# A change to a kernel

A Trainium2 kernel in raw Bass. Each change is traced through the code before it is run; then its result is given, and at the end why.

## The inputs

From the reference program:

~~~python
D_MODEL = 1024
BATCH = 1
SEQ = 256
DEPTH = 2
N_MIXERS = 2
SSM_EXPAND = 2
SSM_D_INNER = SSM_EXPAND * D_MODEL
SSM_HEADDIM = 64
SSM_N_HEADS = SSM_D_INNER // SSM_HEADDIM
SSM_N_GROUPS = 8
SSM_HEADS_PER_GROUP = SSM_N_HEADS // SSM_N_GROUPS
SSM_D_STATE = 128
SSM_CONV_K = 4
SSM_CHUNK = 128
SSM_CONV_DIM = SSM_D_INNER + 2 * SSM_N_GROUPS * SSM_D_STATE
SSM_IN_DIM = SSM_D_INNER + SSM_CONV_DIM + SSM_N_HEADS
ATTN_HEAD_DIM = 64
ATTN_N_HEADS = D_MODEL // (2 * ATTN_HEAD_DIM)
ATTN_V_DIM = 2 * ATTN_HEAD_DIM
ATTN_QKV_DIM = 3 * D_MODEL
ROT_DIM = ATTN_HEAD_DIM // 4
ROPE_THETA = 500000.0
Q_BLOCK = 128
MOE_GROUPS = 4
MOE_EXPERTS_PER_GROUP = 8
MOE_N_EXPERTS = MOE_GROUPS * MOE_EXPERTS_PER_GROUP
MOE_TOP_K = 2
MOE_D_FF = 512
MOE_BLOCK = 128
DEEPNORM_ALPHA = (2 * DEPTH) ** 0.25
DEEPNORM_BETA = (8 * DEPTH) ** -0.25
NORM_EPS = 1e-5
N_SSM_LAYERS = (DEPTH + N_MIXERS - 1) // N_MIXERS
N_ATTN_LAYERS = DEPTH // N_MIXERS
N_META = 16
EXPAND = 2
BLOCK = 128
def setup_inputs(seed=0):
    out = dict(first_inputs(seed))
    for name, value in second_inputs(seed + 1).items():
        if name != "x":
            out[name + "_2"] = value
    return out
def setup_inputs(seed=0):
    import zlib
    import numpy as np
    out = dict(_drawn_inputs(seed))
    spreads = {}
    factors = {'ssm_d': 5.437,
     'ssm_norm_w': 3.256,
     'attn_lam_k2': 3.53,
     'attn_subln_w': 5.825,
     'norm_g_2': 6.636,
     'mla_g_q_lat_2': 8.0,
     'mla_g_kv_lat_2': 8.0,
     'mla_g_qn_2': 8.0,
     'mla_g_kn_2': 8.0,
     'swa_g_qn_2': 8.0,
     'swa_g_kn_2': 8.0,
     'swa_sink_2': 8.0,
     'lru_b_a_2': 64.0,
     'lru_b_x_2': 63.924,
     'lru_conv_b_2': 8.0}
    for name, (base, spread) in spreads.items():
        noise = np.random.default_rng([zlib.crc32(name.encode()), seed]).standard_normal(out[name].shape)
        drawn = base * np.exp(spread * noise) if base else spread * noise
        out[name] = jnp.asarray(drawn.astype(out[name].dtype))
    for name, factor in factors.items():
        out[name] = (out[name] * factor).astype(out[name].dtype)
    return out
~~~

## The kernel

This version passes the check below. Parts that the changes do not touch are left out, as marked.

~~~python
import itertools
import math
from contextlib import ExitStack
import numpy as np
import concourse.bass as bass
from concourse import mybir
ALU = mybir.AluOpType
ACT = mybir.ActivationFunctionType
AXX = mybir.AxisListType.X
F32 = mybir.dt.float32
BF16 = mybir.dt.bfloat16
I32 = mybir.dt.int32
# ... lines 13 to 39 left out
    def __init__(self, sem, keys, after=None):
        self.sem, self.keys, self.raised, self.after = sem, list(keys), 0, after
# ... lines 42 to 46 left out
    def up(self, *key):
        assert self.keys[self.raised] == key, (self.keys[self.raised], key)
        assert not self.after or self.after.raised == len(self.after.keys)
        self.raised += 1
        return self.sem, 1
# ... lines 52 to 56 left out
    def up(self):
        self.n += 1
        return self.sem, 1
class Banks:
    def __init__(self, banks):
        self.banks, self.i, self.gone, self.at = list(banks), 0, {}, {}
    def take(self, key, gone):
        b = self.banks[self.i % len(self.banks)]
        self.i += 1
        before, self.gone[id(b)], self.at[key] = self.gone.get(id(b)), gone, b
        return b, before
# ... lines 68 to 76 left out
        self.gone[id(b)] = gone
# ... lines 78 to 81 left out
def bc(ap, axis, n):
    a = ap.unsqueeze(axis)
    s = list(a.shape)
    s[axis] = n
    return a.broadcast_to(s)
def area(t, at, shape):
    n = int(np.prod(shape))
    ap = t[:, at:at + n]
    if len(shape) == 2:
        ap = ap.rearrange("p (a b) -> p a b", a=shape[0])
    elif len(shape) == 3:
        ap = ap.rearrange("p (a b c) -> p a b c", a=shape[0], b=shape[1])
    elif len(shape) == 4:
        ap = ap.rearrange("p (a b c d) -> p a b c d", a=shape[0], b=shape[1], c=shape[2])
    return ap
# ... lines 97 to 105 left out
def build(nc, A, out):
    ctx = ExitStack()
    with ctx:
# ... lines 109 to 114 left out
        def then(before, *ranges):
            return Sig(before.sem, each(*ranges), before)
        ps = [ctx.enter_context(nc.psum_tensor(f"ps{i}", [128, 512], F32)) for i in range(8)]
        ring_t = sb("ring", [128, NSLOT, 4096])
        acum_rows = nc.dram_tensor("acum_rows", (32, 256), F32, kind="Internal").ap()
        cF = sb("cF", [128, 3, 128])
        ident, triu, triS = cF[:, 0, :], cF[:, 1, :], cF[:, 2, :]
# ... lines 122 to 124 left out
        ones = sb("ones", [128, 128])
# ... lines 126 to 133 left out
        xT, hm = xl[:, 0:3072].rearrange("p (k t) -> p k t", k=8), xl[:, 3072:4096]
# ... lines 135 to 138 left out
        work = sb("work", [128, 7680])
# ... lines 140 to 146 left out
        def hrows(t):
            return h[:, t, :] if t < 2 else hm
        def kview(k, n, n0=0, w=None):
            return lambda v: v[:, 0:k * n].rearrange("p (k n) -> p k n", k=k)[:, :, n0:n0 + (w or n)]
        def src(w, r0, r1, c0, c1):
            return w[r0:r1, c0:c1].rearrange("(k p) n -> p k n", p=128)
        def project(e, bout, lhs, rhs, ks, start=True, stop=True):
            ks = list(ks)
            for k in ks:
                i = e.matmul(bout, lhs(k), rhs(k), start=start and k == ks[0], stop=stop and k == ks[-1])
            return i
# ... lines 158 to 163 left out
        NORMS = [(s, t) for s in ("m0", "f0", "m1", "f1") for t in range(2)]
# ... lines 165 to 167 left out
        ln_out = Sig(sem("ln_out"), [k + (i,) for k in NORMS for i in range(2)])
# ... lines 169 to 173 left out
        dtA_in, acum_mm, dte_d, expa_e = (sig(n, range(1)) for n in ("dtA_in", "acum_mm", "dte_d", "expa_e"))
# ... lines 175 to 181 left out
        mm_S, S0_in = sig("mm_S", G8), sig("S0_in", G8)
# ... lines 183 to 209 left out
        sc_mm, sc_max, sc_exp = sig("sc_mm", H8, range(2)), sig("sc_max", H8), sig("sc_exp", H8, range(2))
# ... lines 211 to 214 left out
        spl_abs, spl_ln = then(dt_abs, range(1)), then(dt_ln, range(1))
        ZR = [(0, 2), (0, 0), (0, 1), (1, 2), (1, 0), (1, 1)]
        z_sq, z_var, z_rs = Sig(y_sq.sem, ZR, y_sq), Sig(y_var.sem, ZR, y_var), Sig(sem("z_rs"), ZR)
        mz_in, mzT_in = then(ygT_in, range(1)), then(cs_in, range(1))
        mx_in = then(mzT_in, range(1))
        z_in = Sig(y_norm.sem, ZR[1:], y_norm)
        z_mm = Sig(tr_y.sem, [k + (n,) for k in ZR for n in range(2 if k[0] or k[1] < 2 else 1)], tr_y)
        zT_in = Sig(gated.sem, [k + (n,) for k in ZR[1:] for n in range(2)], gated)
        lat_mm = Sig(out_mm.sem, each((2, 0, 1), range(2)), out_mm)
        lat_in, lat_m = then(mz_in, range(2), range(2)), then(off_in, (1, 0))
        kp_in, hm_zero = then(dtA_in, range(1)), then(sl_rs, range(1))
        cleared = then(hm_zero, range(1))
# ... lines 227 to 233 stand in the diff
        pk_in = Sig(sem("pk_in"), [k for k in pq_in.keys if k[0] < 5])
        pq_m, pk_m, kp_u = then(dte_d, range(4, 8)), then(e_sub, (4,)), sig("kp_u", range(4))
        NR = [(0, 0), (1, 0)] + [x for u in range(1, 8) for x in ([(0, u), (1, u)] if u <= 4 else [(0, u)])]
        nr_sq, nr_var, nr_rs, nr_in = (Sig(sem(n), NR) for n in ("nr_sq", "nr_var", "nr_rs", "nr_in"))
        TU = [(i, u, j) for i, u in NR for j in range(3 if u < 4 else 2)]
        tu_mm, tu_in = Sig(sem("tu_mm"), TU), Sig(sem("tu_in"), TU)
        es_mm = Sig(mm_seg.sem, [(u, j, t) for u in U8 for j in range(2) for t in range(2 if j else 3)], mm_seg)
        es_exp = then(nega_e, U8, range(2), range(3))
# ... lines 242 to 245 left out
        ev_mm, ev_in, mv_in = sig("ev_mm", U8, range(2)), sig("ev_in", U8, range(2)), then(acT_in, range(1, 4))
# ... lines 247 to 258 left out
        class Ring:
# ... lines 260 to 272 left out
            def view(self, *key):
                s = self.chunks[key][0]
                return xl[:, :] if s == NSLOT else ring_t[:, s, :]
# ... lines 276 to 280 left out
        ring = Ring()
# ... lines 282 to 358 left out
        gx, hx, hTx = area(big, 2048, (512,)), area(big, 2560, (512,)), area(big, 3072, (4, 128))
# ... lines 360 to 364 left out
        m = Arena(work, 7680)
# ... lines 366 to 368 left out
        oT = area(big, 0, (8, 256))
        qT = [area(big, 2048, (4, 256)), area(big, 3072, (4, 256))]
        kT = [area(ring_t[:, NSLOT - 1, :], i * 1024, (4, 256)) for i in range(2)]
        m = Arena(small, 704)
        m(32)
        zss, zrs = m(3, 2), m(4)
        s2 = [m(3, 2), m(3, 2)]
# ... lines 376 to 381 stand in the diff
        lat, junk = area(work, m.at, (3, 704)), area(work, m.at + 2112, (384,))
        sqb_q, uq = m(3, 2, 192), m(3, 2, 64)
        es, pt = [m(3, 272), m(3, 272)], [m(3, 272), m(3, 272)]
        RQ, RK = m(3, 2, 64), m(3, 2, 64)
        tail = ring_t[:, NSLOT - 2:NSLOT, :].rearrange("p s n -> p (s n)")
# ... lines 387 to 392 left out
        yT = area(big, 0, (16, 272))
        rt = lnb[:, :, :].rearrange("p a b -> p (a b)")
        squares = [sqb_q, area(rt, 576, (3, 2, 192))]
        cM, sM = area(rt, 0, (3, 32)), area(rt, 96, (3, 32))
        cS, sS = area(rt, 192, (3, 64)), area(rt, 384, (3, 64))
        m = Arena(work, 7680)
# ... lines 399 to 404 left out
        gate_b, up_b, th_b, row_b = ps[0], ps[1], ps[1], ps[2:4]
        def swt_b(p):
            return ps[0] if p else ps[1]
        macc = [[ps[4], ps[5]], [ps[6], ps[7]]]
        oacc = [[ps[2], ps[3]], [ps[7], ps[5]]]
        ab, eb, ob = Banks(ps), Banks(ps), Banks(ps)
        def tensor_warm(e, bank, n):
            for i in range(n):
                e.matmul(bank[:, :], identb, negU.rearrange("p a b -> p (a b)"), start=True, stop=True)
# ... lines 414 to 418 left out
        def tensor_in(e, g, part):
            i = g % 2
            wv = kview(8, 512)(ring.view("w", g))
# ... lines 422 to 443 left out
        def tensor_scan(e, g, part):
# ... lines 445 to 461 left out
            elif part == 1:
# ... lines 463 to 475 left out
                e.matmul(ps[6][:, 0:256], Bl, xde, start=True, stop=True).then_inc(*mm_S.up(g))
# ... lines 477 to 494 left out
        def tensor_out(e, k0, t, n):
# ... lines 496 to 503 left out
            wv = kview(8, 512)(ring.view("wo", k0, n))
            project(e, oacc[t][n][:, :], lambda k: ygT[:, k, t * 128:(t + 1) * 128], lambda k: wv[:, k - k0, :],
                    range(k0, k0 + 8), start=k0 == 0, stop=k0 == 8).then_inc(*out_mm.up(k0, t, n))
        def tensor_router(e, l, bank, turn, idle):
# ... lines 508 to 510 left out
            for t in range(2):
# ... lines 512 to 515 left out
                for n in range(2):
                    e.wait_ge(*ln_out(s, t, n))
# ... lines 518 to 529 left out
        def tensor_ranks(e, l, bank, counts, idle):
# ... lines 531 to 537 left out
            e.matmul(counts[:, 0:32], ones[:, :], mk[:, 1, :], start=False, stop=True).then_inc(*cnt_mm.up(l))
# ... lines 539 to 708 left out
        def tensor_qkv(e, hg, w, t, ks=range(8)):
# ... lines 710 to 715 left out
            wv = kview(8, 512)(ring.view("qkv", hg, w))
# ... lines 717 to 786 left out
        def tensor_attn_out(e, half, t, n):
# ... lines 788 to 794 left out
            wv = kview(4, 1024)(ring.view("ao", half))[:, :, n * 512:(n + 1) * 512]
# ... lines 796 to 801 left out
        def tensor_attention(e):
            for t in range(2):
                if t == 0:
                    tensor_warm(e, row_b[0], 12)
                for n in range(2):
                    e.wait_ge(*ln_out("f0", t, n))
# ... lines 808 to 814 left out
            e.matmul(ps[7][:, 0:2], ones[:, :], lp, start=True, stop=True).then_inc(*lam_mm.up(0))
# ... lines 816 to 857 left out
        def meta_proj(e, b, lhs, rhs, ks, cols, start=True, stop=True):
            ks = list(ks)
            for k in ks:
                j = k % 4
                i = e.matmul(b[32 * j:32 * j + 16, 0:cols], lhs(k), rhs(k), start=start and k < ks[0] + 4,
                             stop=stop and k > ks[-1] - 4)
            return i
        def mrows(u):
# ... lines 866 to 889 stand in the diff
            for j in range(n // 128):
                b, gone = eb.take(("lT", s, j), lT_in(s, j))
                if gone:
                    e.wait_ge(*gone)
                e.transpose(b[:, 256:272], lat[0:16, 2, a0 + j * 128:a0 + (j + 1) * 128], ident[0:16, 0:16])
            for j in range(n // 128):
                for t in range(2):
                    last = e.transpose(eb["lT", s, j][:, t * 128:(t + 1) * 128],
                                       lat[:, t, a0 + j * 128:a0 + (j + 1) * 128], ident)
                last.then_inc(*lT_mm.up(s, j))
        def tensor_rows(e, name, u, wv, cols, evict, evict_m, done):
            for t in range(3):
                b, gone = eb.take((name, u, t), evict(u, t) if t < 2 else evict_m(u))
                if gone:
                    e.wait_ge(*gone)
                if t < 2:
                    last = project(e, b[:, 0:cols], lambda k: xT[:, k, t * 128:(t + 1) * 128], wv, range(8))
                else:
                    last = meta_proj(e, b, lambda k: mzT[:, k, :], wv, range(8), cols)
                last.then_inc(*done.up(u, t))
        def tensor_proj_q(e, u):
# ... lines 911 to 933 left out
            else:
                if u % 2 == 0:
                    e.wait_ge(*ring("sq", u // 2 - 2))
                wv = kview(8, 512)(ring.view("sq", u // 2 - 2))
                o = (u % 2) * 256
                tensor_rows(e, "pq", u, lambda k: wv[:, k, o:o + 256], 256, pq_in, pq_m, pq_mm)
        def tensor_proj_kv(e, u):
# ... lines 941 to 959 left out
            elif u == 4:
                e.wait_ge(*ring("skv"))
                wv = kview(8, 512)(ring.view("skv"))
# ... lines 963 to 1054 left out
        def tensor_even_out(e, n, k0, t, part=None):
# ... lines 1056 to 1065 left out
            wv = kview(8, 512)(ring.view("eo", n, k0))
            cut = 6 if k0 else 4
            ks = range(8) if part is None else range(cut, 8) if part else range(cut)
            nt = 16 if t == 2 else 128
            first, final = k0 == 0 and ks[0] == 0, k0 == 8 and ks[-1] == 7
            if t == 2:
                last = meta_proj(e, b, lambda k: yT[:, k0 + k, 256:272], lambda k: wv[:, k, :], ks, 512, first, final)
            else:
                last = project(e, b[:, :], lambda k: yT[:, k0 + k, t * 128:t * 128 + nt], lambda k: wv[:, k, :], ks,
                               first, final)
            last.then_inc(*eo_mm.up(n, k0, t, part or 0))
            if k0 == 8 and n == 0 and part != 0:
                eb.give(b, eo_in(n, t))
        def tensor_even(e):
# ... lines 1080 to 1087 stand in the diff
                    b, gone = eb.take(("lat", t, c), lat_in(t, c) if t < 2 else lat_m(c))
                    if gone:
                        e.wait_ge(*gone)
                    if t == 2:
                        e.wait_ge(*ring("lat", c))
                    wv = kview(8, cols)(ring.view("lat", c))
# ... lines 1094 to 1115 stand in the diff
                tensor_even_scores(e, u, 0)
# ... lines 1117 to 1126 stand in the diff
                tensor_even_scores(e, u, 0)
                tensor_even_scores(e, u, 1)
                if u < 7:
                    tensor_proj_q(e, u + 1)
                if u == 7:
# ... lines 1132 to 1165 left out
        def tensor_odd_first(e, name, c0, c1):
            e.wait_ge(*ring("ow", 0))
            wv = kview(8, 512)(ring.view("ow", 0))
            done, gone_in, skip = (oc_mm, oc_in, 0) if name == "oc" else (og_mm, og_in, 16)
            d0 = max(c0, skip)
            for j in range(2):
# ... lines 1172 to 1178 left out
                if c1 == 272:
                    last.then_inc(*done.up(0, j))
        def tensor_odd_conv(e, cb):
            e.wait_ge(*ring("ow", cb))
            wv = kview(8, 512)(ring.view("ow", cb))
# ... lines 1184 to 1189 left out
        def tensor_odd_gate(e, cb):
            wv = kview(8, 512)(ring.view("ow", cb))
            for j in range(2):
# ... lines 1193 to 1195 left out
                project(e, b[:, 0:256], lambda k: wv[:, k, 256 + j * 128:256 + (j + 1) * 128],
                        lambda k: xT[:, k, 16:272], range(8)).then_inc(*og_mm.up(cb, j))
        def tensor_odd_gates(e, cb):
# ... lines 1199 to 1202 left out
            for i, (ki, j, r) in enumerate(each(range(2), range(2), range(2))):
# ... lines 1204 to 1206 left out
                c0 = 16 * r
                e.matmul(b[:, c0:272], wl[:, ki, r, (2 * cb + j) % 8, :], xc[cb % 2][:, j, c0:272], start=True,
                         stop=True).then_inc(*lr_mm.up(cb, i))
        def tensor_odd_out(e, k0, k1, n):
            c0 = k0 // 8 * 8
            e.wait_ge(*ring("oo", c0, n))
            if n == 0:
                e.wait_ge(*y_in(k1 // 2 - 1))
            wv = kview(8, 512)(ring.view("oo", c0, n))
            for nn, t, c, w in OUT:
# ... lines 1217 to 1224 left out
                if k0 != 8:
                    last.then_inc(*oo_mm.up(c0, n, t, c))
# ... lines 1227 to 1246 left out
        def tensor(e):
            e.wait_ge(*zeroed("ones"))
# ... lines 1249 to 1324 left out
        def scalar_mamba(e):
# ... lines 1326 to 1330 left out
            e.activation(t1, t1, ACT.Exp, scale=-1.0).then_inc(*as_.up())
# ... lines 1332 to 1337 left out
            e.activation(expa, acum, ACT.Exp).then_inc(*expa_e.up(0))
# ... lines 1339 to 1343 left out
            for g in range(8):
                e.wait_ge(*mm_cb(g))
                if g:
                    e.wait_ge(*mm_S(g - 1))
                e.copy(Bl, ps[1][:, 0:128]).then_inc(*Bl_in.up(g))
# ... lines 1349 to 1355 left out
                e.wait_ge(*mm_S(g))
                e.copy(S0, ps[6][:, 0:256]).then_inc(*S0_in.up(g))
                e.wait_ge(*gated(g))
                e.activation(xD[:, 0], yv[:, 0], ACT.Square, accum_out=ssq[:, 0:1]).then_inc(*as_.up())
                e.activation(xD[:, 1], yv[:, 1], ACT.Square, accum_out=ssq[:, 1:2]).then_inc(*y_sq.up(g))
# ... lines 1361 to 1364 left out
                e.activation(ygT[:, 2 * g, :], ps[4][:, 0:256], ACT.Copy, scale=C("norm_w", 2 * g)).then_inc(*as_.up())
                e.activation(ygT[:, 2 * g + 1, :], ps[4][:, 256:512], ACT.Copy,
                             scale=C("norm_w", 2 * g + 1)).then_inc(*ygT_in.up(g))
# ... lines 1368 to 1371 left out
            e.wait_ge(*z_rs(0, 2))
            e.activation(hm[0:16], hm[0:16], ACT.Copy, scale=mst[0:16, 0:1]).then_inc(*mz_in.up(0))
        def scalar_mixed(e, l, turn):
            for t in range(2):
                for n in range(2):
                    scalar_turned(e, f"m{l}", t, n, turn[n])
                if l == 0 and t == 0:
                    e.wait_ge(*z_mm(0, 2, 0))
                    for k in range(8):
                        e.activation(mzT[:, k, :], ps[6][:, k * 16:k * 16 + 16], ACT.Copy,
                                     scale=C("ng0", k)).then_inc(*(mzT_in.up(0) if k == 7 else as_.up()))
            e.wait_ge(*xT_in(f"m{l}", 1, 1))
            if l == 0:
                e.wait_ge(*zeroed("xT"))
# ... lines 1386 to 1400 left out
        def scalar_turned_w(e, l, p):
# ... lines 1402 to 1404 left out
            e.copy(SWT[:, p % 2, :, :], swt_b(p)[:, 0:256].rearrange("p (t n) -> p t n", t=2)).then_inc(*swt_in.up(l, p))
        def scalar_moe(e, l):
            e.copy(hb[:, 0], h[:, 0:2, :]).then_inc(*hb1_in.up(l))
# ... lines 1408 to 1410 left out
            e.copy(hb[:, 1], rest).then_inc(*hb2_in.up(l))
            for p in P16:
# ... lines 1413 to 1421 left out
                e.copy(hT, th_b[:, :].rearrange("p (f s) -> p f s", f=4)).then_inc(*hT_in.up(l, p))
# ... lines 1423 to 1432 left out
                e.copy(ys[:, 512:1024], row_b[1][:, :]).then_inc(*ys1.up(l, p))
            crowded(e, l, scalar_crowded, x_act, X_ACT, x_go_act, v)
        def scalar_qkv(e, hg, w, t):
            e.wait_ge(*qkv_mm(hg, w, t))
            e.copy((qs, ks_, vs_[hg])[w][:, t, :], ab["qkv", hg, w, t][:, :]).then_inc(*qkv_in.up(hg, w, t))
# ... lines 1438 to 1443 left out
        def scalar_scores(e, hd):
            i = hd % 2
            e.wait_ge(*sc_max(hd))
# ... lines 1447 to 1452 left out
        def scalar_turned_p(e, hd):
            e.wait_ge(*pT_mm(hd))
            e.copy(aT[hd % 2], ab["pT", hd][:, 0:384].rearrange("p (a b) -> p a b", a=3)).then_inc(*pT_in.up(hd))
        def scalar_values(e, hd):
            b = ab["av", hd]
            e.wait_ge(*av_mm(hd))
            e.copy(osb[:, hd % 4], b[:, 0:256].rearrange("p (t e) -> p t e", t=2)).then_inc(*as_.up())
            e.wait_ge(*as_())
            e.activation(b[:, 0:128], b[:, 0:128], ACT.Square, accum_out=ss[:, hd % 4, 0:1]).then_inc(*as_.up())
            e.activation(b[:, 128:256], b[:, 128:256], ACT.Square, accum_out=ss[:, hd % 4, 1:2]).then_inc(*av_in.up(hd))
        def scalar_subln(e, hg):
            for hp in range(2):
                e.wait_ge(*oT_mm(hg, hp))
                at = 4 * hg + 2 * hp
                e.activation(oT[:, at:at + 2, :], ab["oT", hg, hp][:, :].rearrange("p (h t) -> p h t", h=2),
                             ACT.Copy, scale=C("subln")).then_inc(*oT_in.up(hg, hp))
        def scalar_attention(e):
# ... lines 1470 to 1474 left out
            e.wait_ge(*ln_out("f0", 1, 1))
# ... lines 1476 to 1511 left out
                scalar_scores(e, hd + 1)
                scalar_turned_p(e, hd)
                scalar_values(e, hd)
            scalar_turned_p(e, 7)
            scalar_values(e, 7)
# ... lines 1517 to 1523 stand in the diff
            e.activation(yT[:, n, :], eb["eg", n][:, 0:272], ACT.Silu).then_inc(*eg_in.up(n))
        def two(b, a0):
            return b[:, a0:a0 + 256].rearrange("p (j d) -> p j d", j=2)
        def scalar_proj_q(e, u):
            for t in range(2 if u else 3):
                e.wait_ge(*pq_mm(u, t))
                b = eb["pq", u, t]
                if u < 4:
                    e.copy(UQ[:, t, :, :], b[:, 0:384].rearrange("p (j d) -> p j d", j=2)).then_inc(*pq_in.up(u, t))
                else:
                    e.copy(UQ[:, t, :, 0:128], two(b, 0)).then_inc(*pq_in.up(u, t))
        def scalar_proj_kv(e, u):
            for t in range(2 if u else 3):
# ... lines 1537 to 1539 left out
                e.copy(UK[:, t, :, 0:128], kv4[:, :, 0:128] if u < 4 else two(b, 0)).then_inc(*as_.up())
                e.copy(VM if t == 2 else vb[u % 2][:, t, :, :], kv4[:, :, 128:256] if u < 4 else two(b, 256)).then_inc(*pk_in.up(u, t))
        def scalar_norm(e, i, u):
# ... lines 1543 to 1553 left out
            e.activation(squares[i][:, 0:T, :, 0:D], (UQ, UK)[i][:, 0:T, :, 0:D], ACT.Square).then_inc(*nr_sq.up(i, u))
        def scalar_turned_unit(e, i, u):
            N, RR, M = ((QN, QR, QM), (KN, KR, KM))[i]
            n = 256 if 0 < u < 4 else 272
            for j in range(3 if u < 4 else 2):
                e.wait_ge(*tu_mm(i, u, j))
                b, to = eb["tu", i, u, j], N[u % 2][:, j, :] if j < 2 else RR[u % 2]
                if u == 0:
                    e.copy(M[:, j, :, :], b[:, 256:384].rearrange("p (u t) -> p u t", u=4)[:, :, 0:16]).then_inc(*as_.up())
                if i and j == 1 and 0 < u < 4:
                    e.wait_ge(*tu_in(1, 0, 2))
                    e.copy(N[u % 2][:, :, 256:272], M[:, 0:2, u, :]).then_inc(*as_.up())
                if i and j == 2 and 0 < u:
                    e.copy(RR[u % 2][:, 256:272], M[:, 2, u, :]).then_inc(*as_.up())
                e.copy(to[:, 0:n], b[:, 0:n]).then_inc(*tu_in.up(i, u, j))
        def scalar_even_scores(e, u, j):
            e.wait_ge(*es_max(u, j))
            for t in range(3):
                r, b = (mrows(j), eb["es", u, 0, 2]) if t == 2 else (slice(0, 128), eb["es", u, j, t])
                e.activation(es[j][r, t, :], b[r, 0:272], ACT.Exp, bias=mxn[j][r, t:t + 1],
                             scale=128 ** -0.5 if u >= 4 else 192 ** -0.5,
# ... lines 1575 to 1577 left out
        def scalar_even_turned_p(e, u, j):
            for kt in ((0, 1, 2) if u < 4 else (0, 2)):
                nk = 16 if kt == 2 else 128
                e.wait_ge(*tp_mm(u, j, kt))
                e.copy(pt[j][0:nk, kt, :], eb["tp", u, j, kt][0:nk, 0:272]).then_inc(*tp_a.up(u, j, kt))
        def scalar_latent_sums(e, t):
            for s, (a0, n) in enumerate(((0, 384), (384, 256))):
                e.wait_ge(*as_())
                i = e.activation(junk[:, 0:n], lat[:, t, a0:a0 + n], ACT.Square, scale=n ** -0.5,
                                 accum_out=s2[0][:, t, s:s + 1])
                i.then_inc(*(l_sq.up(t) if s else as_.up()))
        def scalar_latent(e, s):
            n, gname, dT = ((384, "gq", cqT), (256, "gkv", ckT))[s]
            for j in range(n // 128):
                e.wait_ge(*lT_mm(s, j))
                e.activation(dT[:, j, 0:272], eb["lT", s, j][:, 0:272], ACT.Copy, scale=C(gname, j)).then_inc(*lT_in.up(s, j))
        def scalar_even(e):
            e.copy(xT[:, :, 256:272], mzT[:, :, :]).then_inc(*mx_in.up(0))
# ... lines 1596 to 1598 left out
            e.wait_ge(*hm_zero(0))
            e.dma_start(hm[0:16], A["meta"]).then_inc(late, 16)
            e.dma_start(rt[:, 0:576], A["rope"]).then_inc(small_in, 16)
            e.wait_ge(*lat_m(0))
            scalar_latent_sums(e, 2)
# ... lines 1604 to 1610 stand in the diff
            scalar_gate(e, 0)
            scalar_gate(e, 1)
            scalar_latent(e, 0)
# ... lines 1614 to 1621 stand in the diff
            scalar_gate(e, 4)
            scalar_turned_unit(e, 1, 0)
            for u in range(4):
                scalar_proj_q(e, u + 1)
                scalar_even_scores(e, u, 0)
# ... lines 1627 to 1652 left out
            e.activation(spl, spl, ACT.Exp, scale=-1.0).then_inc(*as_.up())
# ... lines 1654 to 1668 left out
        def scalar_odd(e):
            scalar_odd_gate(e, 0)
            for cb in range(8):
# ... lines 1672 to 1681 left out
                for dst, scale, done in ((tt[i], spl, lt_in), (aa[i], sp3, la_in)):
                    for j, r in each(range(2), range(2)):
                        at = 16 * r + 2 * cb + j
                        a = e.activation(dst[:, j, r, 16 * r:272], rr[i][:, j, r, 16 * r:272], ACT.Tanh if done is lt_in else ACT.Exp,
                                         scale=scale[:, at:at + 1])
                        a.then_inc(*(done.up(cb) if j and r else as_.up()))
# ... lines 1688 to 1720 left out
        def vector_mamba(e):
# ... lines 1722 to 1738 left out
            e.tensor_tensor(dtA, dt, bc(nega, 1, 2), ALU.mult).then_inc(*dtA_in.up(0))
# ... lines 1740 to 1745 left out
            e.wait_ge(*expa_e(0))
            e.tensor_tensor(dte, dte, dt[:, 0, :], ALU.mult).then_inc(*vs.up())
            e.wait_ge(*vs())
            for g in range(8):
# ... lines 1750 to 1767 left out
                e.tensor_tensor(xD.rearrange("p t (h q) -> p t h q", h=4), x4,
                                bc(bc(R("ssm_d")[:, hs_], 1, 2), 3, 64), ALU.mult).then_inc(*xd_in.up(g))
                if g < 7:
                    vector_conv(e, g + 1, 0)
                if g == 0:
                    for t in range(2):
                        e.wait_ge(*mm_seg(t))
                        e.tensor_tensor(dec[:, t], ps[4 + t][:, :].rearrange("p (h l) -> p h l", h=4),
                                        bc(acum[:, t, hs_], 2, 128), ALU.subtract).then_inc(*dec_d.up(g, t))
# ... lines 1777 to 1790 left out
                e.tensor_tensor(xde.rearrange("p (h q) -> p h q", h=4),
                                ps[6][:, 0:256].rearrange("p (h q) -> p h q", h=4),
                                bc(expa[:, 1, hs_], 2, 64), ALU.mult).then_inc(*off_in.up(g))
# ... lines 1794 to 1805 left out
        def vector_residual(e, t, n, acc, done):
            hh = h[:, t, n * 512:(n + 1) * 512]
            e.wait_ge(*done(t, n))
            e.scalar_tensor_tensor(out=hh, in0=hh, scalar=ALPHA, in1=acc[n][:, :], op0=ALU.mult,
                                   op1=ALU.add).then_inc(*vs.up())
        def vector_stats(e, t, n):
            e.wait_ge(*vs())
            e.bn_stats(st[:, t, n, :], h[:, t, n * 512:(n + 1) * 512]).then_inc(*vs.up())
# ... lines 1814 to 1870 left out
        def vector_gates(e, l):
# ... lines 1872 to 1884 left out
            e.tensor_tensor(wg, tmp, bc(s4[:, :, 6], 2, 32), ALU.mult).then_inc(*vs.up())
            e.wait_ge(*vs())
            e.tensor_tensor(oh, oh, bc(s4[:, :, 7], 2, 32), ALU.mult).then_inc(*vs.up())
# ... lines 1888 to 1911 left out
        def vector_moe(e, l):
# ... lines 1913 to 1939 left out
            for p in P16:
# ... lines 1941 to 1958 left out
                e.tensor_copy(ys[:, 0:512], row_b[0][:, :]).then_inc(*ys0.up(l, p))
# ... lines 1960 to 1996 left out
        def vector_largest_score(e, hd):
# ... lines 1998 to 2004 left out
            e.tensor_scalar(mxs[i], mxs[i], -(64 ** -0.5), None, ALU.mult).then_inc(*sc_max.up(hd))
# ... lines 2006 to 2018 left out
        def vector_attention(e):
# ... lines 2020 to 2026 left out
            e.tensor_tensor(ang, bc(pf, 2, 8), bc(R("inv"), 1, 2), ALU.mult).then_inc(*vs.up())
# ... lines 2028 to 2056 left out
        def vector_subln(e, hg):
# ... lines 2058 to 2060 left out
            e.tensor_tensor(osb, osb, bc(ss, 3, 128), ALU.mult).then_inc(*sl_in.up(hg))
        def vector_meta_sum(e, x, dst, parts, done):
            for j, part in enumerate(parts):
# ... lines 2064 to 2068 left out
                    a = e.tensor_tensor(dst, x if j == 0 else dst, part, ALU.add)
                a.then_inc(*(done if done and j == 3 else vs.up()))
        def vector_rms_var(e, s, t):
            e.wait_ge(*z_sq(s, t))
            e.scalar_tensor_tensor(out=zrs[:, t:t + 1], in0=zss[:, t, 0:1], scalar=EPS2, in1=zss[:, t, 1:2], op0=ALU.add,
                                   op1=ALU.add).then_inc(*z_var.up(s, t))
# ... lines 2075 to 2087 stand in the diff
            e.tensor_scalar(s2[0][:, t, :], s2[0][:, t, :], EPS2, None, ALU.add).then_inc(*l_var.up(t))
        def vector_latent(e, t):
            e.wait_ge(*l_rs(t))
            if t < 2:
                e.wait_ge(*lat_in(t, 1))
            if t == 2:
                e.wait_ge(*cleared(0))
            for u in (range(4) if t == 2 else range(1)):
                r, to = (slice(0, 16), mrows(u)) if t == 2 else (slice(0, 128), slice(0, 128))
                e.tensor_copy(kp[to, t, :], lat[r, t, 640:704]).then_inc(*(kp_in.up(0) if t == 1 else vs.up()))
            for s, (a0, n) in enumerate(((0, 384), (384, 256))):
                e.tensor_scalar(lat[:, t, a0:a0 + n], lat[:, t, a0:a0 + n], s2[0][:, t, s:s + 1], None,
                                ALU.mult).then_inc(*(l_in.up(t) if s else vs.up()))
        def vector_norm(e, i, u):
            T = 2 if 0 < u < 4 else 3
            U, UR, ss2, sq = (x[:, 0:T] for x in (*((UQ, RQ), (UK, RK))[i], s2[0], squares[i]))
# ... lines 2104 to 2109 left out
            e.tensor_scalar(ss2, ss2, 1.0 / D, EPS2, ALU.mult, ALU.add).then_inc(*nr_var.up(i, u))
            e.wait_ge(*nr_rs(i, u))
            e.tensor_tensor(U[:, :, :, 0:D], U[:, :, :, 0:D], bc(ss2, 3, D), ALU.mult).then_inc(*vs.up())
            e.wait_ge(*vs())
            e.tensor_tensor(U[:, :, :, 0:D], U[:, :, :, 0:D], bc(bc(grow, 1, 2), 1, T), ALU.mult).then_inc(*vs.up())
# ... lines 2115 to 2134 left out
        def vector_even_scores(e, u, j):
            wide = u >= 4
            scale = 128 ** -0.5 if wide else 192 ** -0.5
# ... lines 2138 to 2142 left out
            if wide:
                snk = R("sink")[:, 2 * (u - 4) + j:2 * (u - 4) + j + 1]
                e.tensor_scalar(mxn[j], mxn[j], scale, snk, ALU.mult, ALU.max).then_inc(*vs.up())
# ... lines 2146 to 2152 left out
            else:
                e.tensor_scalar(mxn[j], mxn[j], -scale, None, ALU.mult).then_inc(*es_max.up(u, j))
# ... lines 2155 to 2164 left out
        def vector_values(e, u, j):
            hd = 2 * u + j
            e.wait_ge(*ev_mm(u, j))
            e.wait_ge(*eg_in(hd))
# ... lines 2169 to 2173 left out
        def vector_even_res(e, n, t):
            e.wait_ge(*eo_mm(n, 8, t, 1 if n == 0 and t < 2 else 0))
            hh, b = hrows(t)[:, n * 512:(n + 1) * 512], eb["eo", n, t]
# ... lines 2177 to 2182 left out
        def vector_even(e):
            def done(t, n):
                return last_mm(1, n, t)
            def meta_latents(c):
                a0, cols = ((0, 512), (512, 192))[c]
                e.wait_ge(*lat_mm(2, c))
# ... lines 2189 to 2211 stand in the diff
                vector_latent_var(e, t)
                vector_latent(e, t)
            vector_norm(e, 0, 0)
            vector_norm(e, 1, 0)
            for u in range(4):
# ... lines 2217 to 2321 left out
        def vector(e):
            e.memset(ones[:, :], 1.0).then_inc(*zeroed.up("ones"))
            e.memset(halves[:, :], -0.5).then_inc(*vs.up())
            e.memset(xT[:, :, 256:384], 0.0).then_inc(*zeroed.up("xT"))
# ... lines 2326 to 2339 left out
        def pool_rsqrt(e, x, before, done):
            n = halves[:, 0:int(np.prod(x.shape[1:]))]
            if len(x.shape) == 3:
                n = n.rearrange("p (a b) -> p a b", a=x.shape[1])
            e.wait_ge(*before)
            e.tensor_tensor(x, x, n[0:x.shape[0]], ALU.pow).then_inc(*done)
        def gpsimd(e):
# ... lines 2347 to 2355 left out
            for t in range(2):
                pool_rsqrt(e, rs_[:, t:t + 1], ln_var("m1", t), ln_rs.up("m1", t))
            pool_rsqrt(e, rs_[:, 0:1], ln_var("f1", 0), ln_rs.up("f1", 0))
            pool_rsqrt(e, zrs[:, 0:1], z_var(0, 0), z_rs.up(0, 0))
# ... lines 2360 to 2366 left out
            pool_rsqrt(e, rs_[:, 1:2], ln_var("f1", 1), ln_rs.up("f1", 1))
            pool_rsqrt(e, zrs[:, 1:2], z_var(0, 1), z_rs.up(0, 1))
            for t in (2, 0, 1):
                pool_rsqrt(e, s2[0][:, t, :], l_var(t), l_rs.up(t))
            for u in range(5):
# ... lines 2372 to 2383 stand in the diff
            for t in (2, 0, 1):
                pool_rsqrt(e, zrs[:, t:t + 1], z_var(1, t), z_rs.up(1, t))
            for cb in range(8):
                e.wait_ge(*lr_in(cb, 7))
                e.wait_ge(*oc_in(cb, 1))
                e.tensor_tensor(ii[cb % 2], ii[cb % 2], bc(xc[cb % 2], 2, 2), ALU.mult).then_inc(*ix_in.up(cb))
        def sync_load(e, w, *key):
            if ring.before(*key):
                e.wait_ge(*ring.before(*key))
            e.dma_start(ring.view(*key)[:, 0:w.shape[-1]], w).then_inc(ring(*key)[0], 16)
# ... lines 2394 to 2480 left out
def host_layout(I):
# ... lines 2482 to 2537 left out
    def rows(w, *cols):
# ... lines 2539 to 2595 left out
~~~

## The check

Each version is built for the chip and then run in the instruction-level simulator with its race detector on. The run must end, and the outputs must be finite and agree with the reference within bounds. A version can fail by a data race, a semaphore race, a deadlock, NaN or inf, wrong values, a read of memory that it has not written, or a refusal by the build. The simulator fills memory that was never written with NaN and refuses most reads of bytes that still belong to an earlier tile.

## Change 1, to the kernel above

~~~diff
--- before.py
+++ after.py
@@ -227,7 +227,8 @@
         l_sq, l_var, l_rs, l_in = (sig(n, (2, 0, 1)) for n in ("l_sq", "l_var", "l_rs", "l_in"))
         LT = [(0, 0), (0, 1), (0, 2), (1, 0), (1, 1)]
         lT_mm, lT_in = Sig(sem("lT_mm"), LT), Sig(sem("lT_in"), LT)
-        eg_mm, eg_in = then(mm_S, range(16)), then(expa_e, range(16))
+        rz_mm, rz_in = then(mm_S, range(2)), then(sc_max, range(2))
+        eg_mm, eg_in = then(rz_mm, range(16)), then(expa_e, range(16))
         PQ = [(u, t) for u in U8 for t in range(2 if 0 < u < 4 else 3)]
         pq_mm, pk_mm = Sig(mm_y.sem, PQ, mm_y), Sig(mm_off.sem, [k for k in PQ if k[0] < 5], mm_off)
         pq_in = Sig(sem("pq_in"), [(u, t) for u in U8 for t in range(2 if u else 3)])
@@ -376,6 +377,9 @@
         mxn, sm, esk = [m(3), m(3)], [m(3), m(3)], m(3)
         spl, sp2, sp3 = m(32), m(32), m(32)
         zt = [area(work, 4608 + t * 1024, (1024,)) for t in range(3)]
+        xTu = [area(work, 4608 + t * 1024, (8, 128)) for t in range(2)]
+        zdiag = [area(work, 6656 + t * 128, (128,)) for t in range(2)]
+        zjunk = [area(work, 2112 + i * 512, (512,)) for i in range(4)]
         m = Arena(work, 7680)
         kp = m(3, 64)
         cqT, ckT = m(3, 384), m(2, 384)
@@ -866,24 +870,37 @@
             return slice(32 * u, 32 * u + 16) if u < 4 else slice(0, 16)
         def tensor_rms(e, s, t):
             nt = (128, 128, 16)[t]
-            e.wait_ge(*z_in(s, t))
+            if s:
+                e.wait_ge(*z_in(s, t))
             for n in range(2):
                 b, gone = eb.take(("z", s, t, n), zT_in(s, t, n))
                 if gone:
                     e.wait_ge(*gone)
+                if s == 0:
+                    e.wait_ge(*ln_out("f1", t, n))
                 for k in range(4):
-                    last = e.transpose(b[:, k * 128:k * 128 + nt], zt[t][0:nt, (4 * n + k) * 128:(4 * n + k + 1) * 128],
+                    rows = zt[t] if s else h[:, t]
+                    last = e.transpose(b[:, k * 128:k * 128 + nt], rows[0:nt, (4 * n + k) * 128:(4 * n + k + 1) * 128],
                                        ident[0:nt, 0:nt])
                 last.then_inc(*z_mm.up(s, t, n))
-        def tensor_gate(e, n):
-            if n % 4 == 0:
-                e.wait_ge(*ring("eg", n // 4))
-            b, gone = eb.take(("eg", n), eg_in(n))
+        def tensor_gate(e, n, ks=range(8)):
+            if ks[0] == 0:
+                if n % 4 == 0:
+                    e.wait_ge(*ring("eg", n // 4))
+                b, gone = eb.take(("eg", n), eg_in(n))
+                if gone:
+                    e.wait_ge(*gone)
+            j, wv = n % 4, kview(8, 512)(ring.view("eg", n // 4))
+            last = project(e, eb["eg", n][:, 0:272], lambda k: wv[:, k, j * 128:(j + 1) * 128], lambda k: xT[:, k, 0:272],
+                           ks, start=ks[0] == 0, stop=ks[-1] == 7)
+            if ks[-1] == 7:
+                last.then_inc(*eg_mm.up(n))
+        def tensor_scale_rows(e, t):
+            b, gone = eb.take(("rz", t), rz_in(t))
             if gone:
                 e.wait_ge(*gone)
-            j, wv = n % 4, kview(8, 512)(ring.view("eg", n // 4))
-            project(e, b[:, 0:272], lambda k: wv[:, k, j * 128:(j + 1) * 128], lambda k: xT[:, k, 0:272],
-                    range(8)).then_inc(*eg_mm.up(n))
+            e.wait_ge(*z_in(0, t))
+            e.matmul(b[:, 0:128], ones[:, :], zdiag[t], start=True, stop=True).then_inc(*rz_mm.up(t))
         def tensor_latent(e, s):
             a0, n, dT = ((0, 384, cqT), (384, 256, ckT))[s]
             e.wait_ge(*l_in(1))
@@ -1080,8 +1097,10 @@
             e.wait_ge(*mzT_in(0))
             for t in (2, 0, 1):
                 if t == 0:
-                    tensor_warm(e, row_b[0], 17)
+                    tensor_warm(e, row_b[0], 4)
                     tensor_rms(e, 0, 0)
+                if t == 1:
+                    tensor_scale_rows(e, 0)
                 for c, (a0, cols) in enumerate(((0, 512), (512, 192))):
                     if t == 0 and c == 1:
                         tensor_rms(e, 0, 1)
@@ -1094,22 +1113,27 @@
                     if t < 2:
                         for n in range(2):
                             e.wait_ge(*zT_in(0, t, n))
-                            last = project(e, b[:, 0:cols], lambda k: xT[:, k, t * 128:(t + 1) * 128],
+                            last = project(e, b[:, 0:cols], lambda k: xTu[t][:, k, :],
                                            lambda k: wv[:, k, :], range(4 * n, 4 * n + 4), n == 0, n == 1)
                     else:
                         last = meta_proj(e, b, lambda k: mzT[:, k, :], lambda k: wv[:, k, :], range(8), cols)
                     last.then_inc(*lat_mm.up(t, c))
+                    if t == 1 and c == 0:
+                        tensor_scale_rows(e, 1)
             e.wait_ge(*mx_in(0))
+            e.wait_ge(*rz_in(1))
             tensor_gate(e, 0)
             tensor_gate(e, 1)
             tensor_latent(e, 0)
+            tensor_gate(e, 2, range(4))
             tensor_proj_q(e, 0)
             tensor_latent(e, 1)
+            tensor_gate(e, 2, range(4, 8))
             tensor_proj_kv(e, 0)
-            tensor_gate(e, 2)
             tensor_gate(e, 3)
             tensor_turn_unit(e, 0, 0)
             tensor_gate(e, 4)
+            tensor_gate(e, 5, range(4))
             tensor_turn_unit(e, 1, 0)
             for u in range(4):
                 tensor_proj_q(e, u + 1)
@@ -1117,10 +1141,11 @@
                 tensor_even_scores(e, u, 1)
                 tensor_proj_kv(e, u + 1)
                 tensor_even_turn_p(e, u, 0)
-                tensor_gate(e, 2 * u + 5)
+                tensor_gate(e, 2 * u + 5, range(8) if u else range(4, 8))
                 tensor_even_turn_p(e, u, 1)
+                tensor_gate(e, 2 * u + 6, range(4))
                 tensor_even_values(e, u, (0, 1))
-                tensor_gate(e, 2 * u + 6)
+                tensor_gate(e, 2 * u + 6, range(4, 8))
                 tensor_turn_unit(e, 0, u + 1)
                 tensor_turn_unit(e, 1, u + 1)
             for u in range(4, 8):
@@ -1517,7 +1542,7 @@
             scalar_subln(e, 1)
         def scalar_square(e, s, t, n):
             e.wait_ge(*(eo_in(n, t) if s else ln_out("f1", t, n)))
-            e.activation(zt[t][:, n * 512:(n + 1) * 512], hrows(t)[:, n * 512:(n + 1) * 512], ACT.Square, scale=1.0 / 32,
+            e.activation(zt[t][:, n * 512:(n + 1) * 512] if s else zjunk[2 * t + n], hrows(t)[:, n * 512:(n + 1) * 512], ACT.Square, scale=1.0 / 32,
                          accum_out=zss[:, t, n:n + 1]).then_inc(*(z_sq.up(s, t) if n else as_.up()))
         def scalar_gate(e, n):
             e.wait_ge(*eg_mm(n))
@@ -1604,7 +1629,9 @@
             for t in range(2):
                 for c, (a0, cols) in enumerate(((0, 512), (512, 192))):
                     e.wait_ge(*lat_mm(t, c))
-                    e.copy(lat[:, t, a0:a0 + cols], eb["lat", t, c][:, 0:cols]).then_inc(*lat_in.up(t, c))
+                    e.wait_ge(*z_rs(0, t))
+                    e.activation(lat[:, t, a0:a0 + cols], eb["lat", t, c][:, 0:cols], ACT.Copy,
+                                 scale=zrs[:, t:t + 1]).then_inc(*lat_in.up(t, c))
                 e.wait_ge(*lat_in(t, 1))
                 e.wait_ge(*l_sq(0 if t else 2))
                 scalar_latent_sums(e, t)
@@ -1614,8 +1641,8 @@
             scalar_proj_q(e, 0)
             scalar_latent(e, 1)
             scalar_norm(e, 0, 0)
+            scalar_gate(e, 2)
             scalar_proj_kv(e, 0)
-            scalar_gate(e, 2)
             scalar_norm(e, 1, 0)
             scalar_gate(e, 3)
             scalar_turned_unit(e, 0, 0)
@@ -2075,13 +2102,20 @@
         def vector_rms_rows(e, s, t):
             e.wait_ge(*z_rs(s, t))
             e.tensor_scalar(zt[t], hrows(t), zrs[:, t:t + 1], None, ALU.mult).then_inc(*z_in.up(s, t))
+        def vector_rms_scaled(e, t):
+            e.wait_ge(*rz_mm(t))
+            e.tensor_tensor(xT[:, :, 128 * t:128 * t + 128], xTu[t], bc(eb["rz", t][:, 0:128], 1, 8),
+                            ALU.mult).then_inc(*rz_in.up(t))
+        def vector_rms_diag(e, t):
+            e.wait_ge(*z_rs(0, t))
+            e.tensor_scalar(zdiag[t], ident, zrs[:, t:t + 1], None, ALU.mult).then_inc(*z_in.up(0, t))
         def vector_rms_turned(e, s, t):
             gname, nt = ("ng0", "ng1")[s], (128, 128, 16)[t]
             c0 = 128 * t if s == 0 else (16, 144, 0)[t]
             for n in range(2):
                 e.wait_ge(*z_mm(s, t, n))
-                e.tensor_tensor(xT[:, 4 * n:4 * n + 4, c0:c0 + nt],
-                                eb["z", s, t, n][:, :].rearrange("p (k t) -> p k t", k=4)[:, :, 0:nt],
+                o = xT[:, 4 * n:4 * n + 4, c0:c0 + nt] if s else xTu[t][:, 4 * n:4 * n + 4, :]
+                e.tensor_tensor(o, eb["z", s, t, n][:, :].rearrange("p (k t) -> p k t", k=4)[:, :, 0:nt],
                                 bc(C(gname, 4 * n, 4), 2, nt), ALU.mult).then_inc(*zT_in.up(s, t, n))
         def vector_latent_var(e, t):
             e.wait_ge(*l_sq(t))
@@ -2189,23 +2223,25 @@
                 vector_meta_sum(e, None, lat[0:16, 2, a0:a0 + cols],
                                 [eb["lat", 2, c][32 * j:32 * j + 16, 0:cols] for j in range(4)], lat_m.up(c))
             vector_ln(e, "f1", 0, macc[0], done)
+            vector_rms_turned(e, 0, 0)
             vector_residual(e, 1, 0, macc[1], done)
             vector_stats(e, 1, 0)
+            vector_residual(e, 1, 1, macc[1], done)
+            vector_stats(e, 1, 1)
             vector_rms_var(e, 0, 0)
-            vector_residual(e, 1, 1, macc[1], done)
-            vector_rms_rows(e, 0, 0)
-            vector_stats(e, 1, 1)
-            vector_rms_turned(e, 0, 0)
             vector_ln_var(e, "f1", 1)
             vector_ln_gain(e, "f1", 1)
             vector_ln_bias(e, "f1", 1)
             for a in (mxn[0], mxn[1], sm[0], sm[1]):
                 e.memset(a, 1.0).then_inc(*vs.up())
+            vector_rms_turned(e, 0, 1)
+            vector_rms_diag(e, 0)
+            vector_rms_var(e, 0, 1)
             meta_latents(1)
-            vector_rms_var(e, 0, 1)
-            vector_rms_rows(e, 0, 1)
-            vector_rms_turned(e, 0, 1)
             meta_latents(0)
+            vector_rms_diag(e, 1)
+            vector_rms_scaled(e, 0)
+            vector_rms_scaled(e, 1)
             vector_latent_var(e, 2)
             vector_latent(e, 2)
             for t in range(2):
@@ -2372,12 +2408,12 @@
                 T = 2 if 0 < u < 4 else 3
                 if u:
                     pool_rsqrt(e, s2[0][:, 0:T], nr_var(0, u), nr_rs.up(0, u))
+                else:
+                    pool_rsqrt(e, s2[0], nr_var(0, 0), nr_rs.up(0, 0))
                 if u < 4:
                     e.wait_ge(*kp_in(0))
                     e.wait_ge(*pk_mm(u, T - 1))
                     e.tensor_copy(UK[:, 0:T, :, 128:192], bc(kp[:, 0:T], 2, 2)).then_inc(*kp_u.up(u))
-                if not u:
-                    pool_rsqrt(e, s2[0], nr_var(0, 0), nr_rs.up(0, 0))
                 pool_rsqrt(e, s2[0][:, 0:T], nr_var(1, u), nr_rs.up(1, u))
             for u in range(5, 8):
                 pool_rsqrt(e, s2[0], nr_var(0, u), nr_rs.up(0, u))
~~~

### Trace

1. The diff, hunk by hunk.
- Sigs: `rz_mm` (2 keys, after `mm_S`), `rz_in` (2 keys, after `sc_max`); `eg_mm` now follows `rz_mm`.
- Areas of `work`: `xTu[t]` at 4608 and 5632 (1024 each), `zdiag[t]` at 6656 and 6784 (128 each), `zjunk[i]` at 2112 + 512i, four of them.
- `tensor_rms`: for s = 0 it transposes `h[:, t]` after `ln_out("f1", t, n)`.
- `tensor_gate` takes a range `ks`; the bank is taken when `ks[0] == 0` and `eg_mm` is raised when `ks[-1] == 7`. `tensor_scale_rows` is new and takes an `eb` bank.
- `tensor_even`: warm 17 to 4, two row-scale matmuls, latents from `xTu`, and gates 2, 5, 6, 8, 10, 12 in halves.
- Scalar: squares go to `zjunk`, latents are scaled by `zrs`, gate 2 moves ahead of `scalar_proj_kv(e, 0)`.
- Vector: `vector_rms_scaled`, `vector_rms_diag`, `vector_rms_turned` into `xTu`, and a new order.
- Pool: `nr_rs(0, 0)` now precedes the `UK` copy.

2. Semaphores. Do the chained Sigs keep their order? `up` asserts `self.after.raised == len(self.after.keys)`. Tensor raises `rz_mm(0)` before lat(1,0), `rz_mm(1)` after it, and only then calls `tensor_gate(e, 0)`, so `eg_mm` starts with `rz_mm` full. `rz_in` is raised by Vector, as `sc_max` is. `z_in` keys (0,0), (0,1) are raised by diag 0 and then diag 1; `zT_in` follows `ZR[1:]`. `lat_m` has keys (1, 0), and Vector still calls `meta_latents(1)` first. Whether an omitted Sig is also chained to `sc_max` is not printed.

3. Areas. `kp` is 192, `cqT` 1152 and `ckT` 768, so `m.at` = 2112 and `lat` is 2112..4224. `zjunk` is 2112..4160 and lies over `lat`. Does a square overwrite a latent? `lat[0:16, 2]` is written by `meta_latents`, which Vector issues after `vector_rms_var(e, 0, 1)`, and that waits `z_sq(0, 1)`. The scalar writes of `lat[:, t]` wait `z_rs(0, t)`, which follows the squares of that t; `lat[:, 0]` spans `zjunk[0]` and part of `zjunk[1]`, both t = 0. `lat[:, 1]` spans parts of `zjunk[1]` and `zjunk[2]`, and its wait is `z_rs(0, 1)`. Those overlaps are ordered. Whether the MoE tiles in `work` at 2112..3136 are still read for row half 1 when `scalar_square(e, 0, 0, n)` runs rests on omitted lines.

4. `zdiag` is 6656..6912. After `lat`, the arena places `sqb_q` at 2112, `uq` at 3264, `es` at 3648..5280, `pt` at 5280..6912 and `RQ` at 6912. `zdiag` and `xTu` lie under `es` and `pt` only, which are written after scores. Scores need projections from `xT`/`cqT`, and PE issues them after `e.wait_ge(*rz_in(1))`. That closes it.

5. Arithmetic of the row scale. `ones.T @ zdiag[t]` puts `zrs[token]` in every partition at column token. `vector_rms_scaled` multiplies `xTu[t]` by it, broadcast over 8 k. The latent product has tokens on partitions, so `scale=zrs[:, t:t + 1]` gives the same scaling. The operands are legal: one PSUM input for the Vector multiply, a [P, 1] scale for the activation.

6. Vector, Tensor and Scalar waits in the opening. PE needs `ln_out("f1", 0, n)` for z(0,0); Vector gives it in `vector_ln(e, "f1", 0, ...)` and then waits `z_mm(0, 0, n)`. PE reaches that after the t = 2 latents, which use fresh banks. Pool's order (`z_rs(0,0)`, then `ln_rs("f1", 1)`) matches Vector's (`rms_var(0,0)`, then `ln_var("f1", 1)`). No cycle.

7. The `eb` rotation, with `b = self.banks[self.i % len(self.banks)]` and eight banks. lat(2,0) ps0, lat(2,1) ps1, z(0,0,·) ps2, ps3, lat(0,0) ps4, z(0,1,·) ps5, ps6, lat(0,1) ps7. Then rz(0) ps0 (waits `lat_m(0)`), lat(1,0) ps1, rz(1) ps2, lat(1,1) ps3. ps6 held `macc[1][0]`; its residual precedes `ln_out("f1", 1, n)`, on which PE now waits. All of these waits are met.

8. Gate 2 in halves. gate 0 ps4, gate 1 ps5, lT(0,·) ps6, ps7, ps0, gate 2 ps1. Between the halves: pq(0,·) ps2, ps3, ps4 and lT(1,·) ps5, ps6. That is five takes, so ps1 is not reached. The second half finishes it; pk(0,·) then takes ps7, ps0, ps1, the last waiting `eg_in(2)`. Scalar now runs `scalar_gate(e, 2)` before `scalar_proj_kv(e, 0)`, which serves that wait. Gate 2 closes.

9. Gate 5 in halves. gate 3 ps2, tu(0,0,·) ps3, ps4, ps5, gate 4 ps6, then `tensor_gate(e, 5, range(4))` takes ps7 and records `eg_in(5)` as its release. Its other half is `tensor_gate(e, 2 * u + 5, range(8) if u else range(4, 8))`, inside trip u = 0. How many takes lie between? `tensor_turn_unit(e, 1, 0)` has three keys `eb["tu", 1, 0, j]`: ps0, ps1, ps2. `tensor_proj_q(e, 1)` has pq(1,0), pq(1,1): ps3, ps4. `tensor_even_scores(e, 0, 0)` has es(0,0,0..2), read as separate `eb["es", ...]` entries of 272 columns from column 0, so two cannot share a 512-column bank: ps5, ps6, ps7. The eighth take is ps7.

10. Does that take block? `take` returns `before`, here `eg_in(5)`, and the printed callers do `if gone: e.wait_ge(*gone)`; the body of the scores function is omitted. `eg_in(5)` is raised by `scalar_gate(e, 5)` after `e.wait_ge(*eg_mm(5))`, and `eg_mm(5)` is raised only when `ks[-1] == 7`, by PE itself after these scores. PE would wait on its own later instruction. A miscount of the hidden functions does not rescue it: scores(0,0), scores(0,1), pq(1,·) and pk(1,·) alone make 3 + 2 + 2 + 2 = 9 takes before the second half, more than seven. If the wait were absent, the scores would overwrite the open partial sum. `take` as printed does not skip gate 5's bank.

11. Gate 2u+6 in halves. Between them is only `tensor_even_values(e, u, (0, 1))`, with keys `ev_mm(u, j)`: two or so takes. No wrap there.

12. Pool order. `nr_rs(0, 0)` needs `nr_var(0, 0)`, from Scalar's square of pq(0,·), which PE projects before pk(0,·). The printed lines show no cycle.

13. Weighing. The wrap of gate 5's bank occurs on every schedule and stops PE in the scores of u = 0. The overlay of `zjunk` on MoE tiles is only possible and rests on unseen lines. The forecast is a deadlock: PE waits for `eg_in(5)` before it has issued the matmuls that raise `eg_mm(5)`.

Verdict before the run: it deadlocks (chance of passing: 7 in 100).

### Result

The version deadlocked.

~~~text
DeadlockException: Deadlock detected!
simulate(): machine quiescent with 65 timeline(s) still parked — deadlock:
  core 0 I-11380: parked on SemWait { wait: SyncWait { sync_type: semaphore, id: 238, ant_name: Some("es_max"), wait_mode: sem_ge_imm, wait_value: Some(1), wait_reg: None }, receive_overhead_ns: 8 }
  core 0 I-12064: parked on SemWait { wait: SyncWait { sync_type: semaphore, id: 233, ant_name: Some("nr_var"), wait_mode: sem_ge_imm, wait_value: Some(3), wait_reg: None }, receive_overhead_ns: 35 }
  core 0 I-5385: parked on SemWait { wait: SyncWait { sync_type: semaphore, id: 130, ant_name: Some("expa_e"), wait_mode: sem_ge_imm, wait_value: Some(7), wait_reg: None }, receive_overhead_ns: 29 }
[cut]
~~~

## Trying a fix

Steps 9 and 10 found this. `expa_e` has one key before `eg_in`, so the wait for 7 on `expa_e` is `eg_in(5)`; `es_max` at 1 is `es_max(0, 0)`, and `nr_var` at 3 is `nr_var(0, 1)`, both behind PE. The message is cut.

~~~diff
--- before.py
+++ after.py
@@ -1134,5 +1134,4 @@
             tensor_turn_unit(e, 0, 0)
             tensor_gate(e, 4)
-            tensor_gate(e, 5, range(4))
             tensor_turn_unit(e, 1, 0)
             for u in range(4):
@@ -1142,5 +1141,5 @@
                 tensor_proj_kv(e, u + 1)
                 tensor_even_turn_p(e, u, 0)
-                tensor_gate(e, 2 * u + 5, range(8) if u else range(4, 8))
+                tensor_gate(e, 2 * u + 5)
                 tensor_even_turn_p(e, u, 1)
                 tensor_gate(e, 2 * u + 6, range(4))
~~~

Gate 5 now takes its bank and finishes in one call, so no other take can meet its open sum. The split of gates 2, 6, 8, 10 and 12 stays, with five takes or likely two inside. In trip 0 the scores then wait for `tu_in` and `eg_in(4)`, raised earlier. Left are the moved take of gate 2u+6, whose Scalar order is left out, and a hidden Sig chained to `sc_max` or `mm_S`. Both look unlikely. Chance of passing: 83 in 100.

The patched version passed the check.

The pass confirms that issuing gate 5 whole removes the wait. It does not confirm the order of takes that the forecast gives inside the scores, which rests on left-out lines, and the patched version was not run on a chip. The patch cures the fault and gives up only the split of gate 5; the split of gates 2, 6, 8, 10 and 12 stays. The two hunks were tested only together.

## Why change 1 failed

The rule comes from the code: `take` hands out the banks of its rotation in turn and skips none that an earlier `take` left open, so with all eight banks in the rotation, as here, the eighth take after a bank's take waits for that bank's release. A release that depends on a later instruction of the waiting engine never comes. Before the change each gate was taken and finished in one `tensor_gate` call, so no take fell inside it. The same semaphore wait would hang a chip too (not run).

The trace in hindsight. Steps 9 and 10 decided it, and both hold. The position inside the scores rested on left-out bodies of `tensor_turn_unit`, `tensor_proj_q` and `tensor_even_scores`; the parked waits agree with it.

The word "only" in step 4 is false: `zt` starts at 4608 too, so `zt[0]` and `zt[1]` share the words of `xTu` and `zt[2]` covers `zdiag`. In the printed lines `zt` is now written for s = 1 alone, so this played no part in the deadlock.

The doubt of step 3, `zjunk` over MoE tiles, and step 11's "two or so takes" concern lines that the patched version keeps. Its pass settles them for the checker, not for the chip.

To carry over. When a matmul group is split over a rotating set of banks, count the takes between its halves: if they reach the number of banks, the engine waits for a release that its own later half must trigger.
